# Transformer block with block attention, gated linear attention and sixteen routed experts

A Trainium2 kernel in Tile, and a series of changes to it. Each change is traced through the code, then its result is given.

The kernel normalises 1024 tokens, projects them for a block attention and a gated linear attention, merges both through `w_out`, and then runs a router, sixteen experts of 128 tokens each and a gated embedding product. Most matrix products run as three matmuls on a high and a low half that `split` or `parts` makes from a raw weight piece. In the expert phase 192 pieces go through `next_pool`, which walks the list `cycle` over the raw pools, while `gather` fetches the token rows of each expert and an accumulating scatter adds the results to `h_d`. The tail restarts the pool order, builds `wp`, `pT`, `pws` and the four pieces of `wg`, and reloads the rows of `h_d` for `front` and `ple`. The order of reads and writes comes from tracked tile accesses, from the slots of each tag, and from `tc.issue_after` where a queue position matters.

## The inputs

The reference program's inputs, by name, type and shape:

~~~text
x: float32 [1, 1024, 1024]
p: float32 [1, 1, 1024, 256]
positions: int32 [1, 1024]
norm_mix: float32 [1, 1024]
w_in: float32 [1, 1024, 5920]
gla_gate_up_fwd: float32 [1, 16, 512]
gla_gate_bias_fwd: float32 [1, 512]
gla_gate_up_bwd: float32 [1, 16, 512]
gla_gate_bias_bwd: float32 [1, 512]
attn_sink: float32 [1, 8]
gla_norm: float32 [1, 1024]
w_branch_attn: float32 [1, 512, 1024]
w_branch_gla: float32 [1, 1024, 1024]
w_out: float32 [1, 1024, 1024]
norm_ffn: float32 [1, 1024]
w_router: float32 [1, 1024, 16]
w_exp_gate: float32 [1, 16, 1024, 1024]
w_exp_up: float32 [1, 16, 1024, 1024]
w_exp_down: float32 [1, 16, 1024, 1024]
norm_ple: float32 [1, 1024]
w_ple_gate: float32 [1, 1024, 1024]
w_ple: float32 [1, 256, 1024]
norm_final: float32 [1024]
~~~

## The kernel

This version passes the check below. Parts that the changes do not touch are left out, as marked.

~~~python
import math
from contextlib import ExitStack
import concourse.bass as bass
import concourse.tile as tile
from concourse import mybir
from concourse._compat import with_exitstack
F32 = mybir.dt.float32
F32R = mybir.dt.float32r
BF16 = mybir.dt.bfloat16
I32 = mybir.dt.int32
U8 = mybir.dt.uint8
AF = mybir.ActivationFunctionType
ALU = mybir.AluOpType
PSUM = bass.MemoryType.PSUM
DRAM = bass.MemoryType.DRAM
X = mybir.AxisListType.X
T = 1024
NT = 8
D = 1024
KC = 8
EPS = 1e-6
NE = 16
INV_FREQ = [float(500000.0 ** (-i / 8.0)) for i in range(8)]
C_QA, C_KA, C_QG, C_KG, C_VG, C_RG, C_Z, C_GA, C_GG = 0, 512, 768, 1280, 1792, 2816, 3840, 3872, 4896
# ... lines 25 to 31 left out
):
# ... lines 33 to 39 left out
    def pool(name, bufs=1, side=None, space=None):
        kw = {}
        if side:
            kw["side"] = side
        if space is not None:
            kw["space"] = space
        if space != DRAM:
            kw["reuse_waits"] = "tile"
        return tc.tile_pool(name=name, bufs=bufs, **kw)
    def dump(name, ap):
        if dbg is not None and name in dbg:
            nc.sync.dma_start(dbg[name], ap)
# ... lines 52 to 56 left out
    BUFS = {"mm": 2, "tr": 2, "a": 2, "b": 2}
    def bank(tag="mm"):
        return ps.tile([128, 512], F32, tag=tag, name="ps_" + tag, bufs=BUFS[tag])
    def bcast_row(ap1d, n):
        return bass.AP(tensor=ap1d.tensor, offset=ap1d.offset, ap=[[0, 128], [1, n]])
    def split(hi, lo, src, eng=nc.vector):
        return nc.scalar.copy(hi, src), eng.tensor_sub(lo, src, hi)
    def mm3(out_ps, sh, sl, mh, ml, start, stop):
        nc.tensor.matmul(out_ps, sh, mh, start=start, stop=False)
        nc.tensor.matmul(out_ps, sh, ml, start=False, stop=False)
        nc.tensor.matmul(out_ps, sl, mh, start=False, stop=stop)
    def rstd_of(ssum, n, n_col=1, sp=None):
        sp = sp or small
        eng = nc.vector
        shape = [128, n_col]
        v = sp.tile(shape, F32, name=f"rs_v{n_col}")
        eng.tensor_scalar(v, ssum, 1.0 / n, EPS, op0=ALU.mult, op1=ALU.add)
        y = sp.tile(shape, F32, name=f"rs_y{n_col}")
        t = sp.tile(shape, F32, name=f"rs_t{n_col}")
        eng.tensor_scalar(t.bitcast(I32), v.bitcast(I32), 1, None, op0=ALU.logical_shift_right)
        eng.tensor_scalar(y.bitcast(I32), t.bitcast(I32), -1.0, float(0x5F3759DF), op0=ALU.mult, op1=ALU.add)
        for c in (-3.0, -12.0, None):
            if n_col == 1:
                eng.tensor_scalar(t, y, y, v, op0=ALU.mult, op1=ALU.mult)
            else:
                eng.tensor_mul(t, y, y)
                eng.tensor_mul(t, t, v)
            if c is not None:
                eng.scalar_tensor_tensor(y, t, c, y, op0=ALU.add, op1=ALU.mult)
            else:
                eng.tensor_scalar(t, t, -0.5 / 4096, 1.5 / 16, op0=ALU.mult, op1=ALU.add)
                eng.tensor_mul(y, y, t)
        return y
    ident = const.tile([128, 128], F32, name="ident")
    nc.gpsimd.memset(ident, 1.0)
    nc.gpsimd.affine_select(ident, ident, pattern=[[1, 128]], compare_op=ALU.is_equal,
                            fill=0.0, base=0, channel_multiplier=-1)
    warm = const.tile([128, 1], F32, name="warm")
    nc.vector.memset(warm, 0.0)
    nc.scalar.activation(warm, warm, AF.Sin)
    sA = ExitStack()
    aT_pool = sA.enter_context(pool("aT", side="right"))
    aT_h = aT_pool.tile([128, KC, T], F32R, name="aT_h")
    aT_l = aT_pool.tile([128, KC, T], F32R, name="aT_l")
    sT = ExitStack()
    tmpc = sT.enter_context(pool("tmpc"))
    gst = tmpc.tile([32, 128], F32, name="gst")
    nc.scalar.dma_start(gst[0:8], gla_norm.rearrange("(c p) -> c p", p=128))
# ... lines 105 to 108 left out
    posi = tmpc.tile([8, 128], I32, name="posi")
    nc.scalar.dma_start(posi, positions.rearrange("(c p) -> c p", p=128))
    sinkb = const.tile([128, 8], F32, name="sinkb")
    nc.scalar.dma_start(sinkb, bcast_row(sink, 8))
    posf = tmpc.tile([8, 128], F32, name="posf")
    nc.vector.tensor_copy(posf, posi)
    pt = bank("tr")
    nc.tensor.transpose(pt[:, 0:32], gst, ident[0:32, 0:32])
    nc.tensor.transpose(pt[:, 32:40], posf, ident[0:8, 0:8])
    cols = const.tile([128, 40], F32, name="cols")
    nc.vector.tensor_copy(cols, pt[:, 0:40])
    gnorm, nfcol, plcol, posc = cols[:, 0:8], cols[:, 16:24], cols[:, 24:32], cols[:, 32:40]
    cosT = const.tile([128, 8, 8], F32, name="cosT")
    sinT = const.tile([128, 8, 8], F32, name="sinT")
    jp = tmpc.tile([128, 128], I32, name="jp")
    nc.gpsimd.iota(jp, pattern=[[1, 128]], base=0, channel_multiplier=-1)
    bmask = const.tile([128, 128], U8, name="bmask")
    nc.vector.tensor_scalar(bmask, jp, 0.0, None, op0=ALU.is_lt)
    tri = const.tile([128, 128], BF16, name="tri")
    nc.vector.tensor_scalar(tri, jp, 0.0, None, op0=ALU.is_ge)
    ones = const.tile([128, 128], BF16, name="ones")
    nc.gpsimd.memset(ones, 1.0)
    iot = const.tile([128, 128], BF16, name="iot")
    nc.gpsimd.iota(iot, pattern=[[1, 128]], base=1, channel_multiplier=0, allow_small_or_imprecise_dtypes=True)
    tok = const.tile([128, NT, 2], BF16, name="tok")
    nc.gpsimd.iota(tok[:, :, 0], pattern=[[128, NT]], base=0, channel_multiplier=0, allow_small_or_imprecise_dtypes=True)
    nc.gpsimd.iota(tok[:, :, 1], pattern=[[0, NT]], base=0, channel_multiplier=1, allow_small_or_imprecise_dtypes=True)
    posT = const.tile([128, NT, NE], BF16, name="posT")
    sT.close()
    whl = ctx.enter_context(pool("whl", bufs=4))
    def piece(loads, kc=KC, n=256, hl=None, cuts=1, eng=nc.vector):
        raw = wraw.tile([128, kc, n], F32, tag="raw", name="raw")
        h, l = [(hl or whl).tile([128, kc, n], F32R, tag=x if hl else "hi", name=x) for x in ("wh", "wl")]
        for i in range(cuts):
            ks = slice(i * kc // cuts, (i + 1) * kc // cuts)
            for c0, ap in loads:
                nc.sync.dma_start(raw[:, ks, c0:c0 + ap.shape[1]], ap.rearrange("(c p) n -> p c n", p=128)[:, ks])
        for i in range(cuts):
            ks = slice(i * kc // cuts, (i + 1) * kc // cuts)
            split(h[:, ks], l[:, ks], raw[:, ks], eng)
        return h, l
    def proj_tok(ps_ap, w, t, c0, n):
        tt = slice(t * 128, (t + 1) * 128)
        for k in range(KC):
            mm3(ps_ap, aT_h[:, k, tt], aT_l[:, k, tt], w[0][:, k, c0:c0 + n], w[1][:, k, c0:c0 + n],
                k == 0, k == KC - 1)
    def proj_T(ps_ap, w, half, c0, src=None, nk=KC):
        sh, sl = src or (aT_h, aT_l)
        tt = slice(half * 512, half * 512 + 512)
        for k in range(nk):
            mm3(ps_ap, w[0][:, k, c0:c0 + 128], w[1][:, k, c0:c0 + 128], sh[:, k, tt], sl[:, k, tt],
                k == 0, k == nk - 1)
    sZ = ExitStack()
    zp = sZ.enter_context(pool("zp"))
    em = zp.tile([128, 4, 2, 8], F32, name="em")
    sg_d = dram.tile([2, D, T], F32, name="sg_d")
    m1_d = dram.tile([D, T], F32, name="m1_d")
    oT_d = dram.tile([D, T], F32, name="oT_d")
    b_d = dram.tile([4, 4, 128, 512], F32, name="b_d")
    def gate_piece(g, q):
        base = (C_GA, C_GG)[g]
        return piece([(0, w_in[:, base + q * 256: base + (q + 1) * 256])])
# ... lines 171 to 188 left out
    new_sg = lambda: gp.tile([128, 2, 512], F32, tag="sgr", name="sgr", bufs=2)
    kT_h = atA.tile([128, 2, T], F32R, name="kT_h", bufs=1)
    kT_l = atA.tile([128, T], F32R, name="kT_l", bufs=1)
    va = atA.tile([128, NT, 128], F32, name="va", bufs=1)
    identb = atA.tile([128, 128], BF16, name="identb", bufs=1)
    nc.vector.tensor_copy(identb, ident)
    amask = atA.tile([128, 2, 128], BF16, name="amask", bufs=1)
# ... lines 196 to 200 left out
    nsink = atA.tile([128, 8], F32, name="nsink", bufs=1)
    nc.vector.tensor_scalar(nsink, sinkb, -1.0, None, op0=ALU.mult)
    def rope(dst, t, nh, pre):
        v = dst.rearrange("p (h d) -> p h d", d=64)
        t1, t2 = v[:, :, 0:8], v[:, :, 8:16]
        cs = cosT[:, t].unsqueeze(1).to_broadcast([128, nh, 8])
        sn = sinT[:, t].unsqueeze(1).to_broadcast([128, nh, 8])
        tm = [atA.tile([128, nh, 8], F32, name=f"{pre}{i}", bufs=1) for i in range(4)]
        nc.vector.tensor_tensor(tm[0], t1, cs, op=ALU.mult)
        nc.vector.tensor_tensor(tm[1], t2, sn, op=ALU.mult)
        nc.vector.tensor_tensor(tm[2], t2, cs, op=ALU.mult)
        nc.vector.tensor_tensor(tm[3], t1, sn, op=ALU.mult)
        nc.vector.tensor_sub(t1, tm[0], tm[1])
        nc.vector.tensor_add(t2, tm[2], tm[3])
    def kv_tile(t):
        pq = bank("mm")
        proj_tok(pq[:, 0:256], w_kv, t, 0, 256)
        nc.vector.tensor_copy(va[:, t], pq[:, 128:256])
        kt = atA.tile([128, 128], F32, name="kt", bufs=1)
        nc.scalar.copy(kt, pq[:, 0:128])
        rope(kt, t, 2, "rk")
        return kt
    def k_turned(t, kt):
        pt = bank("a")
        tt = slice(t * 128, (t + 1) * 128)
        nc.tensor.transpose(pt[:, 0:128], kt, ident)
        for g in range(2):
            r, o = [slice(i * 64, i * 64 + 64) for i in (g, 1 - g)]
            nc.scalar.copy(kT_h[r, g, tt], pt[r, 0:128])
            nc.gpsimd.tensor_copy(kT_h[o, g, tt], kT_h[r, g, tt])
            nc.vector.tensor_sub(kT_l[r, tt], pt[r, 0:128], kT_h[r, g, tt])
    qts, qT, w_q = [], {}, []
    def q_proj(t):
        qt = qtp.tile([128, 512], F32, name="qt")
        pq = bank("b")
        for g in range(2):
            proj_tok(pq[:, g * 256:(g + 1) * 256], w_q[g], t, 0, 256)
        nc.scalar.copy(qt.rearrange("p (c g d) -> p g c d", g=2, d=64),
                       pq.rearrange("p (g c d) -> p g c d", g=2, d=64))
        rope(qt, t, 8, "rq")
        qts.append(qt)
    with pool("wqp") as wqp, pool("pro", bufs=2) as pro, pool("pro1") as pro1:
        nmix = gp.tile([128, D], F32, tag="sgr", name="nmix", bufs=2)
        ss = pro1.tile([128, NT], F32, name="ssx")
        xts = []
        def load_x(t):
            xt = pro.tile([128, D], F32, name="xt", bufs=4)
            nc.sync.dma_start(xt, x[t * 128:(t + 1) * 128])
            xts.append(xt)
# ... lines 250 to 258 left out
        def norm_tile(t):
            if t + 4 < NT:
                load_x(t + 4)
            if t in (0, 1, 2, 4, 6):
                grp = range(t, t + (2 if t > 1 else 1))
                for u in grp:
                    junk = pro.tile([128, D], F32, name="a")
# ... lines 266 to 269 left out
            a = pro.tile([128, D], F32, name="a")
# ... lines 271 to 278 left out
        def rotary():
            invf = pro1.tile([128, 8], F32, name="invf")
            for i in range(8):
                nc.vector.memset(invf[:, i:i + 1], INV_FREQ[i])
            ang = pro1.tile([128, 8, 8], F32, name="ang")
            nrd = pro1.tile([128, 8, 8], F32, name="nrd")
            nc.vector.tensor_tensor(ang, posc.unsqueeze(2).to_broadcast([128, 8, 8]),
                                    invf.unsqueeze(1).to_broadcast([128, 8, 8]), op=ALU.mult)
            MAGIC = 12582912.0
# ... lines 288 to 310 left out
    zT = zu.tile([128, T], F32R, name="zT")
    U = zu.tile([128, 2, 512], F32R, name="U")
    def z_proj():
        with pool("zw") as zw:
            wz = zw.tile([128, KC, 128], F32, name="wz")
# ... lines 316 to 319 left out
            wz_h = zw.tile([128, KC, 128], F32R, name="wz_h")
            wz_l = zw.tile([128, KC, 128], F32R, name="wz_l")
# ... lines 322 to 329 left out
            U0 = zw.tile([128, 2, 512], F32, name="U0")
# ... lines 331 to 337 left out
            ul = zw.tile([128, 2, 512], F32, name="ul")
            nc.vector.tensor_sub(ul, U0, U)
            pidx = zw.tile([128, 1], I32, name="pidx")
            nc.gpsimd.iota(pidx, pattern=[[0, 1]], base=0, channel_multiplier=1)
            lowm = zw.tile([128, 1], F32, name="lowm")
            nc.vector.tensor_scalar(lowm, pidx, 97.0, None, op0=ALU.is_equal)
            him = zw.tile([128, 1], F32, name="him")
# ... lines 345 to 351 left out
    with pool("lp") as lp:
        one = lp.tile([128, 128], F32, name="one")
        nc.gpsimd.memset(one, 1.0)
        for h in range(4):
            if h in (1, 3):
                gate_proj(0, h // 2 + 1, new_sg)
            lt = lp.tile([128, 4, 512], F32, name="lt", bufs=2)
            lm = lp.tile([128, 4, 512], F32, name="lm", bufs=2)
# ... lines 360 to 368 left out
            mid = small.tile([128, 4, 2, 2], F32, name="mid")
# ... lines 370 to 386 left out
    def q_tile(t):
        pt = bank("tr")
        for c in range(4):
            nc.tensor.transpose(pt[:, c * 128:(c + 1) * 128], qts[t][:, c * 128:(c + 1) * 128], ident)
        qhl = ap2.tile([128, 2, 4, 128], F32R, name="qT")
        pt = pt.rearrange("p (c t) -> p c t", c=4)
        for g in range(2):
            r, o = [slice(i * 64, i * 64 + 64) for i in (g, 1 - g)]
            nc.scalar.copy(qhl[r, g], pt[r])
            nc.vector.tensor_sub(qhl[o, g], pt[r], qhl[r, g])
        qT[t] = qhl
    atT = {}
    def attn_block(b):
        lo_b, hi_b = max(0, b - 1), min(NT - 1, b + 1)
        nk = hi_b - lo_b + 1
        if b % 4 == 0:
            atT[b // 4] = (ap2.tile([128, 4, 512], F32R, name="atT_h", bufs=1),
                           ap2.tile([128, 4, 512], F32R, name="atT_l", bufs=1))
# ... lines 405 to 409 left out
        for cp in range(2):
            cs = slice(2 * cp, 2 * cp + 2)
            sm = [[ap2.tile([128, 384], F32, name="sm", bufs=6) for _ in range(2)] for _ in range(2)]
            nmx = small.tile([128, 2, 2], F32, name="nmx")
            den = small.tile([128, 2, 2], F32, name="den")
# ... lines 415 to 433 left out
            es = small.tile([128, 2, 2], F32, name="es")
            nc.vector.tensor_add(es, sinks[0][:, :, cs], nmx)
            nc.scalar.activation(es, es, AF.Exp)
            rd = small.tile([128, 2, 2], F32, name="rd")
# ... lines 438 to 444 left out
            for j in range(nk):
# ... lines 446 to 450 left out
                pT = ap2.tile([128, 512], F32, name="PT", bufs=3)
# ... lines 452 to 458 left out
    def m1_half(half, q):
        wba_v = w_ba.rearrange("(g c d) n -> g d c n", g=2, d=64)
        hs = slice(half * 512, half * 512 + 512)
        raw = wraw.tile([128, 4, 512], F32, tag="raw", name="raw")
        for g in range(2):
            nc.sync.dma_start(raw[g * 64:(g + 1) * 64], wba_v[g][:, :, q * 512:(q + 1) * 512])
        wh, wl = [whl.tile([128, 4, 512], F32R, tag="hi", name=x) for x in ("wh", "wl")]
        split(wh, wl, raw)
        for c2 in range(2):
            sg = gp.tile([128, 2, 512], F32, tag="sgr", name="sgr", bufs=2)
# ... lines 469 to 491 left out
    gnh = g2.tile([128, 8], F32, name="gnh")
    nc.vector.tensor_scalar(gnh, gnorm, 0.5, None, op0=ALU.mult)
    def gla_head(h):
        hc = slice(h * 128, (h + 1) * 128)
        w_v = piece([(0, w_in[:, C_VG + h * 256:C_VG + (h + 1) * 256])])
        v_h = g2.tile([128, NT, 256], F32R, name="v_h")
        v_l = g1.tile([128, NT, 256], F32R, name="v_l")
# ... lines 499 to 506 left out
        egm = g2.tile([128, 2, 8], F32, name="egm", bufs=2)
        Q = {}
        def half_qk(half):
            qr = g1.tile([128, 512], F32, name="qr")
            kr = g1.tile([128, 512], F32, name="kr")
            pq = bank()
            proj_T(pq, w_qk, half, 0)
            nc.scalar.mul(qr, pq, 128.0 ** -0.5)
            pk = bank()
            proj_T(pk, w_qk, half, 128)
            nc.scalar.copy(kr, pk)
            return qr, kr
        def quarter(u, qr, kr):
            ls = slice((u % 2) * 256, (u % 2) * 256 + 256)
            b = g1.tile([128, 512], F32, name="b", bufs=2)
            nc.sync.dma_start(b, b_d[h, u])
            ep = g1.tile([128, 2, 256], F32, name="ep", bufs=2)
            en = g1.tile([128, 2, 256], F32, name="en", bufs=2)
# ... lines 525 to 533 left out
            qf = (g2.tile([128, 256], F32R, name="qf_h", bufs=4), g2.tile([128, 256], F32R, name="qf_l", bufs=4))
            qb = (g1.tile([128, 256], F32R, name="qb_h", bufs=2), g1.tile([128, 256], F32R, name="qb_l", bufs=2))
# ... lines 536 to 541 left out
            ktk = (g1.tile([128, 2, 2, 128], F32R, name="ktk_h", bufs=2),
                   g1.tile([128, 2, 2, 128], F32R, name="ktk_l", bufs=2))
# ... lines 544 to 546 left out
        kvf = g2.tile([128, 7, 256], F32, name="kvf")
        oa = g2.tile([128, NT, 256], F32, name="oa")
        def state(prev, f, kv):
            w = g2.tile([128, 256], F32, name="st", bufs=2)
            if prev is None:
                nc.vector.tensor_copy(w, kv)
            else:
                nc.vector.scalar_tensor_tensor(w, prev[0], prev[1], kv, op0=ALU.mult, op1=ALU.add)
            sh = g2.tile([128, 256], F32R, name="sh", bufs=2)
            sl = g2.tile([128, 256], F32R, name="sl", bufs=2)
            nc.scalar.mul(sh, w, f)
            nc.vector.scalar_tensor_tensor(sl, w, f, sh.bitcast(F32), op0=ALU.mult, op1=ALU.subtract)
            return (w, f), (sh, sl)
        st, sp = None, None
        hq = {}
        def ensure(u):
            if u in Q:
                return
            if u // 2 not in hq:
                hq[u // 2] = half_qk(u // 2)
            quarter(u, *hq[u // 2])
        AM = {}
        def intra(u):
# ... lines 570 to 576 left out
            am = g2.tile([128, 2, 128], F32, name="am")
# ... lines 578 to 580 left out
            amh = g1.tile([128, 2, 128], F32R, name="amh")
            aml = g1.tile([128, 2, 128], F32R, name="aml")
# ... lines 583 to 585 left out
        for u in (3, 2, 1, 0):
# ... lines 587 to 589 left out
            for j in (1, 0):
# ... lines 591 to 594 left out
                if n > 0:
                    mm3(pk[:, 1], ktk[0][:, 1, j], ktk[1][:, 1, j], v_h[:, n], v_l[:, n], True, True)
                    ensure((n - 1) // 2)
                    f = small.tile([128, 1], F32, name="fb")
# ... lines 599 to 612 left out
        for n in range(1, 8):
            f = small.tile([128, 1], F32, name="ff")
# ... lines 615 to 621 left out
        rT = g2.tile([128, 2, T], F32, name="rT")
        for c in range(2):
            for half in range(2):
                pr = bank()
                proj_T(pr, w_r, half, c * 128)
                th = g2.tile([128, 512], F32, name="th")
# ... lines 628 to 630 left out
        dst = rT if h < 3 else wraw.tile([128, 2, T], F32, tag="raw", name="raw")
        ss = small.tile([128, NT], F32, name="ss8")
        for n in range(NT):
            jk = g2.tile([128, 256], F32, tag="am", name="jk")
# ... lines 635 to 658 left out
    def slot(p, shape, dt=F32):
        return p.tile([128, *shape], dt, tag="hi" if p is whl else "raw", name="slot")
    def parts(raw, shape, pools, eng=nc.vector):
        hi, lo = [slot(p, shape, F32R) for p in pools]
        nc.scalar.copy(hi, raw)
        if eng is None:
            nc.vector.tensor_sub(lo[:, 0:2], raw[:, 0:2], hi[:, 0:2])
            nc.gpsimd.tensor_sub(lo[:, 2:4], raw[:, 2:4], hi[:, 2:4])
        else:
            eng.tensor_sub(lo, raw, hi)
        return hi, lo
    last_load = [None]
    def loaded(p, shape, ap, queue=nc.sync):
        raw = slot(p, shape)
        last_load[0] = queue.dma_start(raw, ap.rearrange("(c p) n -> p c n", p=128)).ins
        return raw
    def mpiece(w, k0, c0, rawp, pools, eng=nc.vector, gain=None, queue=nc.sync):
        raw = loaded(rawp, (4, 512), w[k0 * 128:(k0 + 4) * 128, c0:c0 + 512], queue)
        if gain is None:
            return parts(raw, (4, 512), pools, eng)
        hi, lo = [slot(p, (4, 512), F32R) for p in pools]
        for k in range(4):
            g = gain[:, k0 + k:k0 + k + 1]
            nc.scalar.mul(hi[:, k], raw[:, k], g)
            nc.vector.scalar_tensor_tensor(lo[:, k], raw[:, k], g, hi[:, k].bitcast(F32), op0=ALU.mult, op1=ALU.subtract)
        return hi, lo
    LL, AA = (whl, whl), (rawA, rawA)
    def bg_load(q, p):
        return loaded(p, (KC, 256), w_bg[:, q * 256:(q + 1) * 256])
# ... lines 688 to 693 left out
    with pool("sgp", bufs=2, side="right") as sgp:
        gate_proj(1, 3, lambda: [sgp.tile([128, 512], F32, name="sgh") for _ in range(2)], w_g)
# ... lines 696 to 700 left out
    for q in range(4):
# ... lines 702 to 706 left out
        for half in range(2):
            hs = slice(half * 512, half * 512 + 512)
            sg = mg.tile([128, 2, 512], F32, name="sg2")
            m1 = mg.tile([128, 2, 512], F32, name="m1r")
            with tc.issue_after(after_oT):
                nc.sync.dma_start(sg, sg_d[1, rows, hs].rearrange("(c p) t -> p c t", p=128))
                nc.sync.dma_start(m1, m1_d[rows, hs].rearrange("(c p) t -> p c t", p=128))
            sg2.append(sg)
            m12.append(m1)
        groups = [(half, c) for half in range(2) for c in range(2)]
        if q == 0:
            order = [(k, g) for k in range(KC) for g in groups]
        else:
            order = [(k, (half, c)) for half in range(2) for k in range(KC) for c in range(2)]
        for k, (half, c) in order:
            if k == 0:
                pms[half, c] = bank("b" if half else "mm")
            hs = slice(half * 512, half * 512 + 512)
            cs = slice(c * 128, c * 128 + 128)
            mm3(pms[half, c], wh[:, k, cs], wl[:, k, cs], oT[k // 2][0][:, k % 2, hs], oT[k // 2][1][:, k % 2, hs],
                k == 0, k == KC - 1)
            if k == KC - 1:
                sg = sg2[half][:, c]
                nc.vector.scalar_tensor_tensor(sg, sg, 1.0, pms[half, c], op0=ALU.add, op1=ALU.mult)
                for i in range(2):
                    ts = slice(i * 256, i * 256 + 256)
                    nc.vector.tensor_add(mT[2 * half + i][:, 2 * q + c], sg[:, ts], m12[half][:, c, ts])
    wo = {(0, 0): mpiece(w_out, 0, 0, wraw, LL)}
    for k, c, pl in ((1, 0, AA), (0, 1, AA), (1, 1, LL)):
        wo[k, c] = mpiece(w_out, 4 * k, 512 * c, wraw if c else rawX, pl)
    sM.close()
    TW = D + NE + 1
    h_d = dram.tile([T, D], F32, name="h_d")
    xn_d = dram.tile([T, TW], F32, name="xn_d")
    so1 = ExitStack()
    o1 = so1.enter_context(pool("o1", side="right"))
    sO = ExitStack()
    o2 = sO.enter_context(pool("o2", bufs=2, side="right"))
    nffn = o2.tile([128, D], F32, name="nffn", bufs=1)
    nc.sync.dma_start(nffn, bcast_row(norm_ffn, D))
    wr = o1.tile([128, KC, 32], F32, name="wr")
    nc.vector.memset(wr, 0.0)
    nc.sync.dma_start(wr[:, :, 0:NE], w_router.rearrange("(c p) e -> p c e", p=128))
    affA = o1.tile([128, NT, NE], F32, name="affA")
    for k in range(KC):
        nc.vector.tensor_scalar(wr[:, k], wr[:, k], nfcol[:, k:k + 1], None, op0=ALU.mult)
    grp = {0: (0, 2), 2: (2, 4), 4: (4, 6), 6: (6, 7), 7: (7, 8)}
    cand = {g: o1.tile([NE, (b - a) * 128], F32, name=f"cand{g}") for g, (a, b) in grp.items()}
    place = {t: cand[g][:, (t - a) * 128:(t - a + 1) * 128] for g, (a, b) in grp.items() for t in range(a, b)}
    top = [o1.tile([NE, 128], F32, name=f"top{i}") for i in range(2)]
    srt = o1.tile([NE, 128], F32, name="srt")
    hs2 = o1.tile([NE, 128], F32, name="hs2")
    def top128(src, dst, n):
        for r in range(min(n, 128) // 8):
            m8 = dst[:, 8 * r:8 * r + 8]
            nc.vector.max(m8, src[:, 0:n])
            if r < min(n, 128) // 8 - 1:
                nc.vector.match_replace(out=src[:, 0:n], in_to_replace=m8, in_values=src[:, 0:n], imm_value=-1.0)
    def larger(dst, a, b):
        nc.vector.tensor_tensor(dst, a, b[:, ::-1], op=ALU.max)
    def merge(b):
        larger(top[1], top[0], b)
        assert ordered([top[1], top[0]], 64) == 1
    def ordered(b, s):
        cur = 0
        while s:
            v = b[cur].rearrange("p (g a s) -> p g a s", a=2, s=s)
            w = b[1 - cur].rearrange("p (g a s) -> p g a s", a=2, s=s)
            nc.vector.tensor_tensor(w[:, :, 0], v[:, :, 0], v[:, :, 1], op=ALU.max)
            nc.vector.tensor_tensor(w[:, :, 1], v[:, :, 0], v[:, :, 1], op=ALU.min)
            cur = 1 - cur
            s //= 2
        return cur
    def sorted2(dst, src):
        a, b = src[:, 0:64], src[:, 64:128][:, ::-1]
        nc.vector.tensor_tensor(dst[:, 0:64], a, b, op=ALU.max)
        nc.vector.tensor_tensor(dst[:, 64:128], a, b, op=ALU.min)
        assert ordered([dst, src], 32) == 0
    def msplit(t):
        hl = slot(rawB, (2, KC, 128), F32R)
        split(hl[:, 0], hl[:, 1], mT[t // 2][:, :, t % 2 * 128:t % 2 * 128 + 128], nc.gpsimd if t else nc.vector)
        return hl
    def p_load(pool_, t0):
        raw = slot(pool_, (2, 4, 256))[:, 0]
        nc.sync.dma_start(raw, p[t0 * 128:(t0 + 4) * 128].rearrange("(c p) n -> p c n", p=128))
        return raw
    def p_turned(raw, pT):
        for g in range(2):
            pt = bank("tr")
            for c in range(4):
                nc.tensor.transpose(pt[:, c * 128:(c + 1) * 128],
                                    raw[:, 2 * g + c // 2, c % 2 * 128:c % 2 * 128 + 128], ident)
            sl = slice(2 * g, 2 * g + 2)
            split(pT[:, 0, sl], pT[:, 1, sl], pt.rearrange("p (t c k) -> p t c k", t=2, c=2))
    def p_product(pw, pT, wp, i):
        for c in range(2):
            cc = slice(c * 512, c * 512 + 512)
            po = bank("b")
            for k in range(2):
                mm3(po, pT[:, 0, i, k], pT[:, 1, i, k], wp[0][:, k, cc], wp[1][:, k, cc], k == 0, k == 1)
            nc.scalar.mul(pw[:, i % 2, cc], po, 0.5)
    for t in range(NT):
        tt = slice(t * 128, (t + 1) * 128)
        ht = o2.tile([128, D], F32, name="ht")
# ... lines 811 to 824 left out
        xa = o2.tile([128, TW], F32, name="xa", bufs=1)
        ss = small.tile([128, 1], F32, name="ss")
        junk = o2.tile([128, D], BF16, name="junk", bufs=1)
        sq = nc.scalar.activation(junk, ht, AF.Square, accum_out=ss).ins
        rs = rstd_of(ss, D)
        hT = o2.tile([128, KC, 128], F32, name="hT", bufs=1)
        for g in range(2):
            pt = bank("tr")
            for c in range(4):
                nc.tensor.transpose(pt[:, c * 128:(c + 1) * 128],
                                    ht[:, (g * 4 + c) * 128:(g * 4 + c + 1) * 128], ident)
            nc.scalar.copy(hT[:, g * 4:g * 4 + 4], pt.rearrange("p (c t) -> p c t", c=4))
        pl = bank("a")
        for k in range(KC):
            g = slice(k % 4 * 32, k % 4 * 32 + 32)
            nc.tensor.matmul(pl[g, 0:128], wr[:, k], hT[:, k], start=k < 4, stop=k >= 4)
        lg4 = o2.tile([128, 128], F32, name="lg4", bufs=1)
        nc.scalar.copy(lg4, pl[:, 0:128])
        pa = bank("a")
        nc.tensor.transpose(pa[:, 0:128], lg4, ident)
        lg = small.tile([128, NE], F32, name="lg")
        nc.vector.tensor_reduce(lg, pa[:, 0:128].rearrange("p (g e) -> p e g", g=4)[:, 0:NE], axis=X, op=ALU.add)
        nmx = small.tile([128, 1], F32, name="nmx1")
        nc.vector.tensor_reduce(nmx, lg, axis=X, op=ALU.max, negate=True)
        nc.vector.tensor_mul(nmx, nmx, rs)
        aff = affA[:, t]
        den = small.tile([128, 1], F32, name="den1")
        nc.scalar.activation(aff, lg, AF.Exp, bias=nmx, scale=rs, accum_out=den)
        rd = small.tile([128, 1], F32, name="rd1")
        nc.vector.reciprocal(rd, den)
        nc.vector.tensor_scalar(aff, aff, rd, None, op0=ALU.mult)
        pa = bank("a")
        nc.tensor.transpose(pa[0:NE, 0:128], aff, ident)
        placed = nc.scalar.copy(place[t], pa[0:NE, 0:128]).ins
        nc.gpsimd.tensor_mul(xa[:, 0:D], ht, nffn)
        nc.gpsimd.tensor_copy(xa[:, D:D + NE], aff)
        nc.gpsimd.tensor_copy(xa[:, D + NE:TW], rs)
        nc.gpsimd.dma_start(xn_d[tt], xa)
        if t == 2:
            p_raw = p_load(rawX, 0)
            with tc.issue_after(sq):
                wp = parts(loaded(rawX, (2, D), w_ple), (2, D), (rawC, rawC), nc.gpsimd)
        if t == 5:
            pT = slot(rawC, (2, 4, 2, 128), F32R)
            with tc.issue_after(sq):
                p_turned(p_raw, pT)
        if t == 2:
            top128(cand[0], top[0], 256)
# ... lines 873 to 880 left out
            merge(srt)
    sO.close()
    eg = ctx.enter_context(pool("eg", bufs=2))
    gtl = o1.tile([NE, 2, 128], F32, name="gtl")
    cg = o1.tile([NE, 2], F32, name="cg")
    larger(gtl[:, 0], top[0], srt)
    nc.vector.tensor_reduce(cg[:, 0:1], gtl[:, 0], axis=X, op=ALU.min)
    nc.vector.tensor_scalar(gtl[:, 1], gtl[:, 0], cg[:, 0:1], None, op0=ALU.is_gt)
    nc.vector.tensor_reduce(cg[:, 1:2], gtl[:, 1], axis=X, op=ALU.add)
    pt = bank("a")
    for i in range(2):
        nc.tensor.transpose(pt[:, i * NE:(i + 1) * NE], cg[:, i:i + 1].to_broadcast([NE, 128]), ident[0:NE, 0:NE])
    thr = o1.tile([128, 2, NE], F32, name="thr")
    nc.vector.tensor_copy(thr, pt[:, 0:2 * NE].rearrange("p (i e) -> p i e", i=2))
    msk = o1.tile([128, 2, NT, NE], BF16, name="msk")
    tb = thr[:, 0:1].to_broadcast([128, NT, NE])
    nc.vector.tensor_tensor(msk[:, 0], affA, tb, op=ALU.is_gt)
    nc.vector.tensor_tensor(msk[:, 1], affA, tb, op=ALU.is_equal)
    pr = bank("a")
    prv = pr[:, 0:256].rearrange("p (a t e) -> p a t e", a=2, t=NT)
    nc.tensor.matmul(pr[:, 0:256], tri, msk.rearrange("p a t e -> p (a t e)"), start=True, stop=False)
    for t in range(NT - 1):
        n = NT - 1 - t
        for a in range(2):
            nc.tensor.matmul(prv[:, a, t + 1:NT], ones, msk[:, a, t:t + 1].to_broadcast([128, n, NE]),
                             start=False, stop=t == NT - 2 and a == 1)
    pr = pr[:, 0:256].rearrange("p (a t e) -> p a t e", a=2, t=NT)
    sl0 = o1.tile([128, NT, NE], F32, name="sl0")
    sl1 = o1.tile([128, NT, NE], F32, name="sl1")
    nc.vector.tensor_tensor(sl0, pr[:, 0], msk[:, 0], op=ALU.mult)
    nc.vector.tensor_tensor(sl1, pr[:, 1], thr[:, 1:2].to_broadcast([128, NT, NE]), op=ALU.add)
    nc.vector.tensor_tensor(sl1, sl1, msk[:, 1], op=ALU.mult)
    nc.vector.tensor_tensor(posT, sl0, sl1, op=ALU.add)
    st = {}
    def tokens(e):
        oh = eg.tile([128, NT, 128], BF16, name="oh", bufs=1)
        nc.vector.tensor_tensor(oh, posT[:, :, e:e + 1].to_broadcast([128, NT, 128]),
                                iot.unsqueeze(1).to_broadcast([128, NT, 128]), op=ALU.is_equal)
        pi = bank("a")
        for t in range(NT):
            nc.tensor.matmul(pi[:, 0:2], oh[:, t], tok[:, t], start=t == 0, stop=t == NT - 1)
        idx = eg.tile([128, 1], I32, name="idx", bufs=NE)
        ins = nc.vector.tensor_scalar(idx, pi[:, 0:1], pi[:, 1:2], None, op0=ALU.add).ins
        st[e] = dict(idx=idx)
        return ins
    def gather(e):
        xg = st[e]["xg"] = eg.tile([128, TW], F32, name="xg", bufs=1)
        return nc.gpsimd.indirect_dma_start(
            out=xg, out_offset=None, in_=xn_d[:, :],
            in_offset=bass.IndirectOffsetOnAxis(ap=st[e]["idx"][:, 0:1], axis=0)).ins
    for e in range(2):
        found = tokens(e)
        if e == 0:
            gathered = gather(0)
    gather(1)
    tokens(2)
    pws = {}
    for i in range(4):
        if i % 2 == 0:
            pw = slot(rawX, (2, D))
        p_product(pw, pT, wp, i)
        pws[i] = pw[:, i % 2]
    so1.close()
    sE = ExitStack()
    e2 = sE.enter_context(pool("e2", side="right"))
    rawD = ctx.enter_context(pool("rawD"))
    cycle = [wraw] * 2 + [rawE] * 2 + [rawB] * 2 + [rawA] * 4 + [rawD] + [rawC] * 4
    n_pieces = [0]
    def next_pool():
        n_pieces[0] += 1
        return cycle[(n_pieces[0] - 1) % len(cycle)]
    def transposed(src, th, tl, g):
        pt = bank("tr")
        for c in range(4):
            nc.tensor.transpose(pt[:, c * 128:(c + 1) * 128],
                                src[:, (g * 4 + c) * 128:(g * 4 + c + 1) * 128], ident)
        split(th[:, g * 4:g * 4 + 4], tl[:, g * 4:g * 4 + 4], pt.rearrange("p (c t) -> p c t", c=4))
    def part(po, src, w, k2, c):
        n = n_pieces[0]
        rows = slice(k2 * 512, k2 * 512 + 512)
        with tc.issue_after(gathered) if 14 <= n < 16 else ExitStack():
            raw = loaded(next_pool(), (4, 512), w[rows, c * 512:c * 512 + 512], nc.gpsimd if 14 <= n < 16 else nc.sync)
        for j in range(2):
            hl = slot(whl, (2, 2, 512), F32R)
            with ExitStack() as es:
                if n < 3:
                    for ins in (found, placed):
                        es.enter_context(tc.issue_after(ins))
                split(hl[:, 0], hl[:, 1], raw[:, 2 * j:2 * j + 2], nc.gpsimd if n < 2 or n % 6 == 3 and j else nc.vector)
            for k in range(2):
                kk = 4 * k2 + 2 * j + k
                mm3(po, src[0][:, kk], src[1][:, kk], hl[:, 0, k], hl[:, 1, k], kk == 0, kk == KC - 1)
    def hl_pair(po, name, **kw):
        return [po.tile([128, KC, 128], F32R, name=name + x, **kw) for x in ("_h", "_l")]
    def begin(e, after=None):
        st[e]["xt"] = hl_pair(e2, "xt")
        col = st[e]["col"] = eg.tile([128, NE + 1], F32, name="col", bufs=NE)
        with tc.issue_after(after) if after else ExitStack():
            nc.scalar.copy(col, st[e]["xg"][:, D:TW])
        for g in range(2):
            transposed(st[e]["xg"], *st[e]["xt"], g)
    begin(0)
    for e in range(NE):
        s = st[e]
        hid = e2.tile([128, D], F32, tag="hid", name="hid", bufs=2)
        hT = hl_pair(e2, "hT")
        for c in range(2):
            cc = slice(c * 512, c * 512 + 512)
            pg = bank("mm")
            for k2 in range(2):
                part(pg, s["xt"], w_eg[e], k2, c)
            silu = nc.scalar.activation(hid[:, cc], pg, AF.Silu, scale=s["col"][:, NE:NE + 1])
            pu = bank("mm")
            for k2 in range(2):
                part(pu, s["xt"], w_eu[e], k2, c)
            nc.vector.scalar_tensor_tensor(hid[:, cc], pu, s["col"][:, NE:NE + 1], hid[:, cc], op0=ALU.mult, op1=ALU.mult)
            transposed(hid, *hT, c)
        pd = [bank("b"), bank("b")]
        for c in range(2):
            part(pd[c], hT, w_ed[e], 0, c)
            if c == 0 and e + 1 < NE:
                begin(e + 1, silu.ins)
        if e + 2 < NE:
            gather(e + 2)
        if e + 3 < NE:
            tokens(e + 3)
        y = e2.tile([128, D], F32, tag="hid", name="y", bufs=2)
        for c in range(2):
            part(pd[c], hT, w_ed[e], 1, c)
            nc.scalar.mul(y[:, c * 512:c * 512 + 512], pd[c], s["col"][:, e:e + 1])
        nc.gpsimd.indirect_dma_start(out=h_d[:, :], in_=y, in_offset=None, compute_op=ALU.add,
                                     out_offset=bass.IndirectOffsetOnAxis(ap=s["idx"][:, 0:1], axis=0))
    def next_slot(shape, dt=F32):
        return slot(next_pool(), shape, dt)
    cycle, n_pieces = [rawC] * 4 + [wraw] * 2 + [rawE] * 2 + [rawB] * 2 + [rawD], [0]
    p_raw = p_load(next_pool(), 4)
    wp = parts(loaded(next_pool(), (2, D), w_ple), (2, D), (next_pool(), next_pool()))
    pT = next_slot((2, 4, 2, 128), F32R)
    p_turned(p_raw, pT)
    wg = {(k, 0): mpiece(w_pg, 4 * k, 0, next_pool(), LL, gain=plcol) for k in range(2)}
    for i in range(4):
        if i % 2 == 0:
            pw = next_slot((2, D))
        p_product(pw, pT, wp, i)
        pws[4 + i] = pw[:, i % 2]
    sE.close()
    f2 = ctx.enter_context(pool("f2", bufs=2, side="right"))
    hs_ = {}
    def rows(src, t, n=2):
        r = next_pool().tile([128, 2, D], F32, tag="raw", name="raw")
        return r, nc.sync.dma_start(r[:, 0:n], src[t * 128:(t + n) * 128].rearrange("(c p) n -> p c n", p=128)).ins
    def keep(d, t, n, r):
        d.update({t + i: r[:, i] for i in range(n)})
    r, first = rows(h_d, 0, 1)
    keep(hs_, 0, 1, r)
    with tc.issue_after(first):
        wg.update({(k, 1): mpiece(w_pg, 4 * k, 512, next_pool(), AA, gain=plcol) for k in range(2)})
        keep(hs_, 1, 2, rows(h_d, 1)[0])
        nfin = next_pool().tile([128, 2, D], F32, tag="raw", name="raw")[:, 0]
        nc.sync.dma_start(nfin, bcast_row(norm_final, D))
        for t in (2, 4, 6):
            keep(hs_, t + 1, 2 if t < 6 else 1, rows(h_d, t + 1, 2 if t < 6 else 1)[0])
    F = {}
    def front(t):
        ht = hs_[t]
        nT = hl_pair(f2, "nT")
        for g in range(2):
            transposed(ht, *nT, g)
        junk = f2.tile([128, D], BF16, name="junk", bufs=1)
        ss = small.tile([128, 1], F32, name="ssf")
        nc.scalar.activation(junk, ht, AF.Square, accum_out=ss)
        rs = rstd_of(ss, D)
        rh = small.tile([128, 1], F32, name="rsh", bufs=4)
        nc.vector.tensor_scalar(rh, rs, 0.5, None, op0=ALU.mult)
        F[t] = ht, nT, rh
    def ple(t):
        tt = slice(t * 128, (t + 1) * 128)
        ht, nT, rh = F[t]
        pw = pws[t]
        last = t == NT - 1
        groups = [(0, 512), (512, 256), (768, 256)] if last else [(0, 512), (512, 512)]
        ss = small.tile([128, 3], F32, name="ss3")
        for i, (c0, n) in enumerate(groups):
            po = bank("mm")
            for k in range(KC):
                w = wg[k // 4, c0 // 512]
                ws = slice(c0 % 512, c0 % 512 + n)
                mm3(po[:, 0:n], nT[0][:, k], nT[1][:, k], w[0][:, k % 4, ws], w[1][:, k % 4, ws], k == 0, k == KC - 1)
            cc = slice(c0, c0 + n)
            sg = f2.tile([128, 512], F32, name="sg3")[:, 0:n]
            nc.scalar.activation(sg, po[:, 0:n], AF.Tanh, scale=rh)
            nc.vector.scalar_tensor_tensor(sg, sg, 1.0, pw[:, cc], op0=ALU.add, op1=ALU.mult)
            nc.vector.tensor_add(ht[:, cc], ht[:, cc], sg)
            nc.scalar.activation(sg, ht[:, cc], AF.Square, accum_out=ss[:, i:i + 1])
        sm = small.tile([128, 1], F32, name="ssm")
        nc.vector.tensor_reduce(sm, ss[:, 0:len(groups)], axis=X, op=ALU.add)
        rs = rstd_of(sm, D)
        for c in range(2):
# ... lines 1079 to 1087 left out
_INS = ['x', 'p', 'positions', 'norm_mix', 'w_in', 'gla_gate_up_fwd', 'gla_gate_bias_fwd',
# ... lines 1089 to 1091 left out
_OUTS = [((1, 1024, 1024), 'float32')]
def kernel(**inputs):
# ... lines 1094 to 1100 left out
    for name in _INS:
        a = _np.ascontiguousarray(inputs[name])
        arrays[f"in_{name}_dram"] = a
        args.append(nc.dram_tensor(f"in_{name}_dram", a.shape, _mybir.dt.from_np(a.dtype), kind="ExternalInput").ap())
    for i, (shape, dtype) in enumerate(_OUTS):
        dt = _mybir.dt.from_np(_np.dtype(dtype))
        args.append(nc.dram_tensor(f"out_{i}_dram", shape, dt, kind="ExternalOutput").ap())
# ... lines 1108 to 1113 left out
~~~

## The check

Each version is built for the chip and then run in the instruction-level simulator with its race detector on. The run must end, and the outputs must be finite and agree with the reference within bounds. A version can fail by a data race (a PSUM bank conflict among them), a semaphore race, a deadlock, NaN or inf, wrong values, a read of memory that it has not written, or a refusal by the build. The simulator fills memory that was never written with NaN and refuses most reads of bytes that still belong to an earlier tile. Tile gives a tile its slot at its first write; tiles of one tag take their slots in the order in which the code first writes them, while other ready work may be reordered; a deadlock over slots is found when the kernel is built.

## Change 1, to the kernel above

~~~diff
--- before.py
+++ after.py
@@ -94,6 +94,12 @@
     warm = const.tile([128, 1], F32, name="warm")
     nc.vector.memset(warm, 0.0)
     nc.scalar.activation(warm, warm, AF.Sin)
+    zero = const.tile([128, 512], BF16, name="zero")
+    nc.vector.memset(zero, 0.0)
+    def keep_warm(n, cols):
+        for _ in range(n):
+            nc.tensor.matmul(bank("b")[:, 0:cols], zero[:, 0:128], zero[:, 0:cols], start=True, stop=True)
+    keep_warm(20, 512)
     sA = ExitStack()
     aT_pool = sA.enter_context(pool("aT", side="right"))
     aT_h = aT_pool.tile([128, KC, T], F32R, name="aT_h")
@@ -910,7 +916,7 @@
     nc.vector.tensor_tensor(sl0, pr[:, 0], msk[:, 0], op=ALU.mult)
     nc.vector.tensor_tensor(sl1, pr[:, 1], thr[:, 1:2].to_broadcast([128, NT, NE]), op=ALU.add)
     nc.vector.tensor_tensor(sl1, sl1, msk[:, 1], op=ALU.mult)
-    nc.vector.tensor_tensor(posT, sl0, sl1, op=ALU.add)
+    placing = nc.vector.tensor_tensor(posT, sl0, sl1, op=ALU.add).ins
     st = {}
     def tokens(e):
         oh = eg.tile([128, NT, 128], BF16, name="oh", bufs=1)
@@ -930,9 +936,7 @@
             in_offset=bass.IndirectOffsetOnAxis(ap=st[e]["idx"][:, 0:1], axis=0)).ins
     for e in range(2):
         found = tokens(e)
-        if e == 0:
-            gathered = gather(0)
-    gather(1)
+        gathered = gather(e)
     tokens(2)
     pws = {}
     for i in range(4):
@@ -958,8 +962,8 @@
     def part(po, src, w, k2, c):
         n = n_pieces[0]
         rows = slice(k2 * 512, k2 * 512 + 512)
-        with tc.issue_after(gathered) if 14 <= n < 16 else ExitStack():
-            raw = loaded(next_pool(), (4, 512), w[rows, c * 512:c * 512 + 512], nc.gpsimd if 14 <= n < 16 else nc.sync)
+        with tc.issue_after(gathered) if 11 <= n < 17 else ExitStack():
+            raw = loaded(next_pool(), (4, 512), w[rows, c * 512:c * 512 + 512], nc.gpsimd if 11 <= n < 17 else nc.sync)
         for j in range(2):
             hl = slot(whl, (2, 2, 512), F32R)
             with ExitStack() as es:
@@ -979,6 +983,8 @@
             nc.scalar.copy(col, st[e]["xg"][:, D:TW])
         for g in range(2):
             transposed(st[e]["xg"], *st[e]["xt"], g)
+    with tc.issue_after(placing):
+        keep_warm(60, 256)
     begin(0)
     for e in range(NE):
         s = st[e]
~~~

The change adds matmuls on a `zero` tile into `bank("b")` through `keep_warm` at two points, rebinds `gathered` to `gather(1)`, and puts the loads of pieces 11 to 16 on the `nc.gpsimd` queue behind it. Two things are to be checked: whether the single `xg` slot can pass to `gather(1)` without waiting on work queued behind it, and whether every unread `bank("b")` tile is released for its next user.

`xg` has `bufs=1`, so the tile of `gather(1)` gets its slot after the reads of `begin(0)`: one `nc.scalar.copy` into `col` and eight transposes, whose `tr` banks `split` empties with its default `eng=nc.vector`. `begin(0)` needs `gather(0)`, which stands ahead, and no weight piece. Pieces 0 to 10 load on `nc.sync`. Pieces 11 to 16 take `rawC` four times and `wraw` twice and feed the end of expert 0 and the start of expert 1. The order `gather(0)`, `begin(0)`, `gather(1)`, loads has no edge backwards.

Each warm tile has one accessor, its matmul, and a release depends on the tile's accessors. The 20 and then 60 tiles therefore alternate over the two slots of `BUFS["b"]`, each freed by its own matmul; 512 fp32 columns are 2048 bytes, one bank. `placing` reads only `sl0` and `sl1`, so it needs none of them. Later tiles in `p_product` and `pd` open with `start=True`, which by the Trainium skill, page "PSUM — Partial Sum Buffer", clears the bank's written bits and overwrites.

Verdict: it passes the check.

Result: the version passed the check.

## Change 2, to the kernel above

~~~diff
--- before.py
+++ after.py
@@ -1012,7 +1012,6 @@
                                      out_offset=bass.IndirectOffsetOnAxis(ap=s["idx"][:, 0:1], axis=0))
     def next_slot(shape, dt=F32):
         return slot(next_pool(), shape, dt)
-    cycle, n_pieces = [rawC] * 4 + [wraw] * 2 + [rawE] * 2 + [rawB] * 2 + [rawD], [0]
     p_raw = p_load(next_pool(), 4)
     wp = parts(loaded(next_pool(), (2, D), w_ple), (2, D), (next_pool(), next_pool()))
     pT = next_slot((2, 4, 2, 128), F32R)
~~~

The change deletes the reassignment of `cycle` and `n_pieces` after the expert loop, so the tail's buffers continue the loop's fifteen-entry pool order. Two things are to be checked: whether `rawA` has slots for the tail's cycle tiles together with the `AA` halves of `wg`, and whether the pools now given to `wp`, `pT` and `pw` have slots that earlier tiles release.

Each expert calls `part` 12 times, so 16 experts leave the count at 192, and 192 % 15 = 12. `p_raw`, the raw `w_ple` and the high half of `wp` take `rawC`; the low half and `pT` take `wraw`; two `wg` raws take `rawE` and both `pw` tiles `rawB`. Then entries 6, 7 and 8, all `rawA`, go to the row tile of `hs_[0]` and the raws of `wg[0, 1]` and `wg[1, 1]`, whose `AA` halves are in `rawA` too.

`rawA` has four slots, as `[rawA] * 4` counts them. `hs_[0]`, the first raw and the pair of `wg[0, 1]` fill them; that raw leaves, and the raw of `wg[1, 1]` enters. `hi` of `wg[1, 1]` is a fifth tile. Its raw stays until `hi` and `lo` are made, and the pair of `wg[0, 1]` stays for every `ple(t)`. `hs_[0]` stays at least until `ple(0)` adds columns 512 to 1023, whose terms `k` = 4 to 7 read `wg[1, 1]`. The circle is closed.

The `rawC`, `wraw` and `rawB` tiles follow loop raws that `split` has consumed, so no fault lies there.

Verdict: it deadlocks.

Result: the version deadlocked.

~~~text
DeadlockException: Deadlock detected!
Tile slot_14836 (needed by I-14838, InstActivation from kernel.py::682) is waiting for a slot of tag 'raw' of pool 'rawA' (bufs=4); all of that tag's slots are held by raw_14820, slot_14824, slot_14825, slot_14834.
If the tiles on a line above must be live at the same time, raise bufs= for their tag or give some of them another tag.
  line 1107, in kernel: with _tile.TileContext(nc) as tc:
~~~

## Change 3, on top of change 1

~~~diff
--- before.py
+++ after.py
@@ -744,6 +744,7 @@
     TW = D + NE + 1
     h_d = dram.tile([T, D], F32, name="h_d")
     xn_d = dram.tile([T, TW], F32, name="xn_d")
+    pw_d = dram.tile([512, D], F32, name="pw_d")
     so1 = ExitStack()
     o1 = so1.enter_context(pool("o1", side="right"))
     sO = ExitStack()
@@ -938,21 +939,26 @@
         found = tokens(e)
         gathered = gather(e)
     tokens(2)
-    pws = {}
     for i in range(4):
         if i % 2 == 0:
             pw = slot(rawX, (2, D))
         p_product(pw, pT, wp, i)
-        pws[i] = pw[:, i % 2]
+        if i % 2:
+            nc.scalar.dma_start(pw_d[(i - 1) * 128:(i + 1) * 128].rearrange("(c p) n -> p c n", p=128), pw)
     so1.close()
     sE = ExitStack()
     e2 = sE.enter_context(pool("e2", side="right"))
     rawD = ctx.enter_context(pool("rawD"))
-    cycle = [wraw] * 2 + [rawE] * 2 + [rawB] * 2 + [rawA] * 4 + [rawD] + [rawC] * 4
+    cycle = [wraw] * 2 + [rawE] * 2 + [rawB] * 2 + [rawC] * 4 + [rawD]
+    pairs = [LL, LL, AA, AA, (rawX, rawX)]
+    first_pairs = pairs[:4] * 2
     n_pieces = [0]
     def next_pool():
         n_pieces[0] += 1
         return cycle[(n_pieces[0] - 1) % len(cycle)]
+    def next_parts():
+        n = n_pieces[0] - 1
+        return first_pairs[n] if n < len(first_pairs) else pairs[(n + 1) % len(pairs)]
     def transposed(src, th, tl, g):
         pt = bank("tr")
         for c in range(4):
@@ -961,19 +967,17 @@
         split(th[:, g * 4:g * 4 + 4], tl[:, g * 4:g * 4 + 4], pt.rearrange("p (c t) -> p c t", c=4))
     def part(po, src, w, k2, c):
         n = n_pieces[0]
-        rows = slice(k2 * 512, k2 * 512 + 512)
-        with tc.issue_after(gathered) if 11 <= n < 17 else ExitStack():
-            raw = loaded(next_pool(), (4, 512), w[rows, c * 512:c * 512 + 512], nc.gpsimd if 11 <= n < 17 else nc.sync)
-        for j in range(2):
-            hl = slot(whl, (2, 2, 512), F32R)
-            with ExitStack() as es:
-                if n < 3:
-                    for ins in (found, placed):
-                        es.enter_context(tc.issue_after(ins))
-                split(hl[:, 0], hl[:, 1], raw[:, 2 * j:2 * j + 2], nc.gpsimd if n < 2 or n % 6 == 3 and j else nc.vector)
-            for k in range(2):
-                kk = 4 * k2 + 2 * j + k
-                mm3(po, src[0][:, kk], src[1][:, kk], hl[:, 0, k], hl[:, 1, k], kk == 0, kk == KC - 1)
+        eng = nc.gpsimd if n < 3 else None if n % 6 == 3 else nc.vector
+        with ExitStack() as es:
+            if n < 5:
+                for ins in (found, placed):
+                    es.enter_context(tc.issue_after(ins))
+            if 6 <= n < 10:
+                es.enter_context(tc.issue_after(gathered))
+            wh, wl = mpiece(w, 4 * k2, 512 * c, next_pool(), next_parts(), eng, queue=nc.gpsimd if 6 <= n < 10 else nc.sync)
+        for k in range(4):
+            kk = 4 * k2 + k
+            mm3(po, src[0][:, kk], src[1][:, kk], wh[:, k], wl[:, k], kk == 0, kk == KC - 1)
     def hl_pair(po, name, **kw):
         return [po.tile([128, KC, 128], F32R, name=name + x, **kw) for x in ("_h", "_l")]
     def begin(e, after=None):
@@ -1018,12 +1022,12 @@
                                      out_offset=bass.IndirectOffsetOnAxis(ap=s["idx"][:, 0:1], axis=0))
     def next_slot(shape, dt=F32):
         return slot(next_pool(), shape, dt)
-    cycle, n_pieces = [rawC] * 4 + [wraw] * 2 + [rawE] * 2 + [rawB] * 2 + [rawD], [0]
     p_raw = p_load(next_pool(), 4)
-    wp = parts(loaded(next_pool(), (2, D), w_ple), (2, D), (next_pool(), next_pool()))
+    wp = parts(loaded(next_pool(), (2, D), w_ple), (2, D), next_parts())
     pT = next_slot((2, 4, 2, 128), F32R)
     p_turned(p_raw, pT)
-    wg = {(k, 0): mpiece(w_pg, 4 * k, 0, next_pool(), LL, gain=plcol) for k in range(2)}
+    wg = {(k, 0): mpiece(w_pg, 4 * k, 0, next_pool(), next_parts(), gain=plcol) for k in range(2)}
+    pws = {}
     for i in range(4):
         if i % 2 == 0:
             pw = next_slot((2, D))
@@ -1040,12 +1044,15 @@
     r, first = rows(h_d, 0, 1)
     keep(hs_, 0, 1, r)
     with tc.issue_after(first):
-        wg.update({(k, 1): mpiece(w_pg, 4 * k, 512, next_pool(), AA, gain=plcol) for k in range(2)})
+        wg.update({(k, 1): mpiece(w_pg, 4 * k, 512, next_pool(), next_parts(), gain=plcol) for k in range(2)})
         keep(hs_, 1, 2, rows(h_d, 1)[0])
+        keep(pws, 0, 2, rows(pw_d, 0)[0])
         nfin = next_pool().tile([128, 2, D], F32, tag="raw", name="raw")[:, 0]
         nc.sync.dma_start(nfin, bcast_row(norm_final, D))
         for t in (2, 4, 6):
             keep(hs_, t + 1, 2 if t < 6 else 1, rows(h_d, t + 1, 2 if t < 6 else 1)[0])
+            if t == 2:
+                keep(pws, t, 2, rows(pw_d, t)[0])
     F = {}
     def front(t):
         ht = hs_[t]
~~~

The change stores the first four `pws` tiles to `pw_d` and reloads them later, splits each weight piece through `mpiece` into pairs from `next_parts`, and uses one eleven-entry `cycle` throughout. Two things are to be checked: whether each `pw` reaches `pw_d` before its rows are reloaded, and whether the tail's `wg`, `pws` and `hs_` tiles get slots without waiting on work that needs them.

`nc.scalar.mul` in `p_product` writes half `i % 2` of `pw`. The store at `i` = 1 covers rows 0 to 255 and the one at `i` = 3 rows 256 to 511; each reads both halves, so it waits for four writes. `pw_d` is a `dram.tile` with tracked accesses, so `rows(pw_d, 0)` and `rows(pw_d, 2)` wait for the store of the same rows. `keep` returns half `i` to `pws[t + i]`, the half that was stored.

After 192 pieces the tail starts at 192 % 11 = 5. `next_parts` gives `wp` the `rawX` pair (n = 193) and `wg` the pairs `LL`, `AA`, `LL`, `AA` (n = 195, 196, 200, 201), four tiles each in `whl` and `rawA`, which `cycle` does not name. `wraw` keeps `pws` 6–7 and `hs_[0]`; `rawB` keeps `hs_` 1–2 and `pws` 0–1. `rawC` keeps `nfin`, `hs_` 3–4, `pws` 2–3 and `hs_` 5–6, once `pT` and three raws are consumed. The one `rawD` slot passes from `pws` 4–5 to `hs_[7]` after the last read of `pws[5]` in `ple(5)`; that read needs `hs_[5]` (through `nT`), `wg` and `pws[5]`, and not `hs_[7]`.

Verdict: it passes the check.

Result: the version passed the check.

## Change 4, to the kernel above

~~~diff
--- before.py
+++ after.py
@@ -930,9 +930,7 @@
             in_offset=bass.IndirectOffsetOnAxis(ap=st[e]["idx"][:, 0:1], axis=0)).ins
     for e in range(2):
         found = tokens(e)
-        if e == 0:
-            gathered = gather(0)
-    gather(1)
+        gathered = gather(e)
     tokens(2)
     pws = {}
     for i in range(4):
@@ -944,7 +942,8 @@
     sE = ExitStack()
     e2 = sE.enter_context(pool("e2", side="right"))
     rawD = ctx.enter_context(pool("rawD"))
-    cycle = [wraw] * 2 + [rawE] * 2 + [rawB] * 2 + [rawA] * 4 + [rawD] + [rawC] * 4
+    cycle = [wraw] * 2 + [rawE] * 2 + [rawB] * 2 + [rawC] * 4 + [rawD]
+    pairs = [LL, LL, AA, AA]
     n_pieces = [0]
     def next_pool():
         n_pieces[0] += 1
@@ -1012,7 +1011,6 @@
                                      out_offset=bass.IndirectOffsetOnAxis(ap=s["idx"][:, 0:1], axis=0))
     def next_slot(shape, dt=F32):
         return slot(next_pool(), shape, dt)
-    cycle, n_pieces = [rawC] * 4 + [wraw] * 2 + [rawE] * 2 + [rawB] * 2 + [rawD], [0]
     p_raw = p_load(next_pool(), 4)
     wp = parts(loaded(next_pool(), (2, D), w_ple), (2, D), (next_pool(), next_pool()))
     pT = next_slot((2, 4, 2, 128), F32R)
~~~

The change binds `gathered` to `gather(1)`, removes `rawA` from `cycle`, defines an unused `pairs`, and lets the tail continue that `cycle` instead of restarting with its own. Two things are to be checked: whether the loads queued behind `gather(1)` can run once `begin(0)` frees `xg`, and whether every long-lived tail tile finds a slot at its continued place in `cycle`.

The one `xg` slot passes to `gather(1)` when `begin(0)` has copied `col` and transposed eight chunks. `begin(0)` uses ScalarE, TensorE and VectorE and the data of `gather(0)`, the earlier entry of the `nc.gpsimd` queue. Behind `gather(1)` stand the loads of pieces 14 and 15, into `cycle` entries 3 (`rawE`) and 4 (`rawB`). They belong to `w_eu` of expert 1, so `begin(0)` does not need them, and they run once `xg` has passed on.

The tail begins at 192 % 11 = 5. `p_raw` takes `rawB`; the raw `w_ple`, both halves of `wp` and `pT` take the four `rawC` entries and are released by `parts` and `p_product`. Those entries then hold `hs_` 1–2, `nfin`, `hs_` 3–4 and `hs_` 5–6. `rawE` holds `pws` 6–7 and `hs_[0]`, and `wraw` holds `pws` 4–5 beside a raw. `rawD` passes from the raw of `wg[0, 0]` to `hs_[7]`. The `LL` halves of `wg` fill the four `whl` slots, and the `AA` halves are four `rawA` tiles, as many as `wo` held there; `cycle` adds none.

Verdict: it passes the check.

Result: the version passed the check.

## Change 5, on top of change 1

~~~diff
--- before.py
+++ after.py
@@ -1018,7 +1018,6 @@
                                      out_offset=bass.IndirectOffsetOnAxis(ap=s["idx"][:, 0:1], axis=0))
     def next_slot(shape, dt=F32):
         return slot(next_pool(), shape, dt)
-    cycle, n_pieces = [rawC] * 4 + [wraw] * 2 + [rawE] * 2 + [rawB] * 2 + [rawD], [0]
     p_raw = p_load(next_pool(), 4)
     wp = parts(loaded(next_pool(), (2, D), w_ple), (2, D), (next_pool(), next_pool()))
     pT = next_slot((2, 4, 2, 128), F32R)
~~~

The change removes the reassignment of `cycle` and `n_pieces` before the tail, which then draws its buffers from the expert loop's order at the count reached. Two things are to be checked: whether the pools drawn for `p_raw`, `wp`, `pT` and `pw` release enough slots, and whether the `AA` halves of `wg` can all be placed beside the row tiles that the continued `cycle` puts in `rawA`.

The count is 12 pieces per expert, 192 in all, and 192 % 15 = 12 in the fifteen-entry order. `p_raw`, the raw `w_ple` and the high half of `wp` come from `rawC`, the low half and `pT` from `wraw`, and the `pw` tiles from `rawB`. The loop raws before them are consumed by `split`, so all of these are placed.

The next draws are `rawE` twice for the column-0 raws of `wg`, `rawB` twice for `pw`, and then entries 6 to 9, all `rawA`: `hs_[0]`, the raws of `wg[0, 1]` and `wg[1, 1]`, and `hs_` 1–2. The `AA` halves add four more tiles to the four slots counted by `[rawA] * 4`.

In code order `hs_[0]`, a raw, and the `hi` and `lo` of `wg[0, 1]` enter; the raw is consumed and the raw of `wg[1, 1]` replaces it. The `hi` of `wg[1, 1]` now finds four holders. The raw waits for that `hi`; the pair waits for every `ple(t)`; `hs_[0]` waits for the second group of `ple(0)`, which multiplies by `wg[1, 1]`. None of the four can leave, so the build finds a deadlock.

Verdict: it deadlocks.

Result: the version deadlocked.

~~~text
DeadlockException: Deadlock detected!
Tile slot_14998 (needed by I-15000, InstActivation from kernel.py::688) is waiting for a slot of tag 'raw' of pool 'rawA' (bufs=4); all of that tag's slots are held by raw_14982, slot_14986, slot_14987, slot_14996.
If the tiles on a line above must be live at the same time, raise bufs= for their tag or give some of them another tag.
  line 1113, in kernel: with _tile.TileContext(nc) as tc:
~~~

## Change 6, on top of change 4

~~~diff
--- before.py
+++ after.py
@@ -942,8 +942,7 @@
     sE = ExitStack()
     e2 = sE.enter_context(pool("e2", side="right"))
     rawD = ctx.enter_context(pool("rawD"))
-    cycle = [wraw] * 2 + [rawE] * 2 + [rawB] * 2 + [rawC] * 4 + [rawD]
-    pairs = [LL, LL, AA, AA]
+    cycle = [wraw] * 2 + [rawE] * 2 + [rawB] * 2 + [rawA] * 4 + [rawD] + [rawC] * 4
     n_pieces = [0]
     def next_pool():
         n_pieces[0] += 1
@@ -957,8 +956,8 @@
     def part(po, src, w, k2, c):
         n = n_pieces[0]
         rows = slice(k2 * 512, k2 * 512 + 512)
-        with tc.issue_after(gathered) if 14 <= n < 16 else ExitStack():
-            raw = loaded(next_pool(), (4, 512), w[rows, c * 512:c * 512 + 512], nc.gpsimd if 14 <= n < 16 else nc.sync)
+        with tc.issue_after(gathered) if 11 <= n < 17 else ExitStack():
+            raw = loaded(next_pool(), (4, 512), w[rows, c * 512:c * 512 + 512], nc.gpsimd if 11 <= n < 17 else nc.sync)
         for j in range(2):
             hl = slot(whl, (2, 2, 512), F32R)
             with ExitStack() as es:
@@ -1011,6 +1010,7 @@
                                      out_offset=bass.IndirectOffsetOnAxis(ap=s["idx"][:, 0:1], axis=0))
     def next_slot(shape, dt=F32):
         return slot(next_pool(), shape, dt)
+    cycle, n_pieces = [rawC] * 4 + [wraw] * 2 + [rawE] * 2 + [rawB] * 2 + [rawD], [0]
     p_raw = p_load(next_pool(), 4)
     wp = parts(loaded(next_pool(), (2, D), w_ple), (2, D), (next_pool(), next_pool()))
     pT = next_slot((2, 4, 2, 128), F32R)
~~~

The change restores the fifteen-entry `cycle` with `rawA` and the tail's separate `cycle`, removes `pairs`, and sends the loads of pieces 11 to 16 through `nc.gpsimd` behind `gathered`. Two things are to be checked: whether those loads and `gather(1)` can issue in order on that queue without a circular wait on `xg`, and whether `rawA` is free for the `AA` halves of `wg` in the tail.

With fifteen entries, pieces 11 to 14 load into `rawC` and pieces 15 and 16 into `wraw`. Their edge puts them behind `gather(1)` on the `nc.gpsimd` queue. `gather(1)` waits for the `xg` tile of `gather(0)`, read by the `col` copy and eight transposes of `begin(0)`. These need `gather(0)` and the `tr` banks, and no piece. `begin(1)`, which frees `xg` for `gather(2)`, waits for `gather(1)`, for `silu` of expert 0 and for the release of that expert's `xt` pair; these need pieces 0 to 7, loaded on `nc.sync`. So nothing ahead on the queue waits for a load behind it.

The tail's own `cycle` starts at entry 0 and holds `rawC`, `wraw`, `rawE`, `rawB` and `rawD`. `hs_[0]` takes entry 9, `rawB`; the raws of `wg[0, 1]` and `wg[1, 1]` take `rawD` and `rawC`. The last loop pieces in `rawA` are 186 to 189 (186 % 15 = 6), and `split` consumes them into `whl`. The `AA` pairs then put four tiles into four entries' worth of slots, with no row tile beside them, and `ple(0)` gets all of `wg`.

Verdict: it passes the check.

Result: the version passed the check.

## Change 7, on top of change 3

~~~diff
--- before.py
+++ after.py
@@ -958,7 +958,7 @@
         return cycle[(n_pieces[0] - 1) % len(cycle)]
     def next_parts():
         n = n_pieces[0] - 1
-        return first_pairs[n] if n < len(first_pairs) else pairs[(n + 1) % len(pairs)]
+        return pairs[n % len(pairs)]
     def transposed(src, th, tl, g):
         pt = bank("tr")
         for c in range(4):
@@ -987,8 +987,6 @@
             nc.scalar.copy(col, st[e]["xg"][:, D:TW])
         for g in range(2):
             transposed(st[e]["xg"], *st[e]["xt"], g)
-    with tc.issue_after(placing):
-        keep_warm(60, 256)
     begin(0)
     for e in range(NE):
         s = st[e]
~~~

The change makes `next_parts` return `pairs[n % len(pairs)]` for every piece and removes the `keep_warm(60, 256)` block before `begin(0)`. Two things are to be checked: whether the pairs picked for the four `wg` pieces fit together in the slots of `whl`, `rawA` and `rawX`, and whether the early piece assigned to `rawX` waits until `pw` there is stored in `pw_d`.

The tail begins at count 192. `p_raw` takes 192, `wp` 193 and `pT` 194; the `wg` pieces fall on n = 195, 196, 200 and 201. Modulo 5 these are 0, 1, 0, 1, and `pairs[0]` and `pairs[1]` are both `LL`. Four pieces thus ask for eight `whl` tiles, and `pool("whl", bufs=4)` has four slots.

`wg[0, 0]` and `wg[1, 0]` fill the four. `ple(t)` reads them for every `t` in the group at column 0. The `hi` of `wg[0, 1]` waits for a fifth slot. The second group of `ple(0)` opens its `mm` bank with a product of `wg[0, 1]`, and the bank of `ple(1)` is a later tile of that tag, first written after it. The reads by `ple(1)` and its successors never come, so the two pairs are never released: a closed circle.

Piece 4 takes `pairs[4]`, the `rawX` pair. Its tiles get their slots after the stores to `pw_d`, the last readers of both `pw` tiles, and `p_product` needs no piece. That place is in order and cannot free `whl`.

Verdict: it deadlocks.

Result: the version deadlocked.

~~~text
DeadlockException: Deadlock detected!
Tile slot_14517 (needed by I-14519, InstActivation from kernel.py::688) is waiting for a slot of tag 'hi' of pool 'whl' (bufs=4); all of that tag's slots are held by slot_14421, slot_14422, slot_14433, slot_14434.
Tile nT_h_14621 (needed by I-14628, InstTensorCopy from kernel.py::63) is waiting for a slot of tag 'nT_h' (without tag= or offset=, a tile's tag is its name) of pool 'f2' (bufs=2); all of that tag's slots are held by nT_h_14553, nT_h_14587.
Tile ps_tr_14737 (needed by I-14738, InstMatmult from kernel.py::965) is waiting for a slot of tag 'tr' of pool 'ps' (bufs=2); all of that tag's slots are held by ps_tr_14623, ps_tr_14630.
[cut]
~~~
